# A change to a kernel

A Trainium2 kernel in Tile. Each change is traced through the code before it is run; then its result is given, and at the end why.

## The inputs

From the reference program:

~~~python
D_MODEL = 2048
BATCH = 1
SEQ = 256
DEPTH = 1
HEAD_DIM = 128
DIL_GROUPS = ((128, 1), (512, 4), (2048, 16))
HEADS_PER_DIL_GROUP = 4
N_HEADS_A = HEADS_PER_DIL_GROUP * len(DIL_GROUPS)
N_HEADS_B = 4
WIDTH_A = N_HEADS_A * HEAD_DIM
WIDTH_B = N_HEADS_B * HEAD_DIM
A_OUT = HEADS_PER_DIL_GROUP * HEAD_DIM
D_IN = 3 * WIDTH_A + 3 * WIDTH_B + 2 * D_MODEL
D_FF = 5632
CONV_WIDTH = 3
PLE_DIM = 256
BLOCK = 128
RMS_EPS = 1e-6
ALIBI_MAX = 8.0
kernel_name = 'hybrid_dilated_stickbreak_convffn'
_drawn_inputs = setup_inputs
def setup_inputs(seed: int = 0) -> dict:
    key = jax.random.key(seed)
    ks = jax.random.split(key, 20)
    f32 = jnp.float32
    def nrm(k, shape, scale):
        return jax.random.normal(k, shape, f32) * scale
    def gain(k):
        return 1.0 + 0.05 * jax.random.normal(k, (DEPTH, D_MODEL), f32)
    return {
        'x': nrm(ks[0], (BATCH, SEQ, D_MODEL), 1.0),
        'p': nrm(ks[1], (DEPTH, BATCH, SEQ, PLE_DIM), 1.0),
        'g_mix_pre': gain(ks[2]),
        'w_in': nrm(ks[3], (DEPTH, D_MODEL, D_IN), D_MODEL ** -0.5),
        'w_branch_a': nrm(ks[4], (DEPTH, A_OUT, D_MODEL), A_OUT ** -0.5),
        'w_branch_b': nrm(ks[5], (DEPTH, WIDTH_B, D_MODEL), WIDTH_B ** -0.5),
        'w_out': nrm(ks[6], (DEPTH, D_MODEL, D_MODEL), D_MODEL ** -0.5),
        'g_mix_post': gain(ks[7]),
        'g_ffn_pre': gain(ks[8]),
        'w_up': nrm(ks[9], (DEPTH, D_MODEL, 2 * D_FF), D_MODEL ** -0.5),
        'conv_w': nrm(ks[10], (DEPTH, CONV_WIDTH, 2 * D_FF), CONV_WIDTH ** -0.5),
        'conv_b': nrm(ks[11], (DEPTH, 2 * D_FF), 0.01),
        'w_down': nrm(ks[12], (DEPTH, D_FF, D_MODEL), D_FF ** -0.5),
        'g_ffn_post': gain(ks[13]),
        'w_ple_in': nrm(ks[14], (DEPTH, PLE_DIM, D_MODEL), PLE_DIM ** -0.5),
        'w_ple_gate': nrm(ks[15], (DEPTH, D_MODEL, D_MODEL), D_MODEL ** -0.5),
    }
def setup_inputs(seed=0):
    import zlib
    import numpy as np
    out = dict(_drawn_inputs(seed))
    spreads = {}
    factors = {'conv_b': 7.201}
    for name, (base, spread) in spreads.items():
        noise = np.random.default_rng([zlib.crc32(name.encode()), seed]).standard_normal(out[name].shape)
        drawn = base * np.exp(spread * noise) if base else spread * noise
        out[name] = __import__('jax').numpy.asarray(drawn.astype(out[name].dtype))
    for name, factor in factors.items():
        out[name] = (out[name] * factor).astype(out[name].dtype)
    return out
~~~

## The kernel

This version passes the check below. Parts that the changes do not touch are left out, as marked.

~~~python
import math
from contextlib import ExitStack
import concourse.bass as bass
import concourse.tile as tile
from concourse import mybir
from concourse._compat import with_exitstack
F32 = mybir.dt.float32
F32R = mybir.dt.float32r
AF = mybir.ActivationFunctionType
OP = mybir.AluOpType
PSUM = bass.MemoryType.PSUM
T = 256
D = 2048
KT = D // 128
DH = 128
NS = 4
NFF = 44
NQ = 4
QT = NFF // NQ
WA, WB = 12, 4
EPS = 1e-6
LNEXP = "natural_log_exp_and_others"
NEG = -1.0e30
NRAW = 5
NSPL = 7
FIRST = 4
HEAD = 7
EARLY = 8
WARM = 8
LATE = 2
PAIRS = 4
DROWS = 10
DSUM = {"down": DROWS // 2, "pg": 2}
SETTLE = dict(even=8, turned=9)
TURNED = {("qk", s, 1): 3 for s in (2, 3)}
TURNED |= {("qk", 1, c): n for c, n in ((0, 1), (1, 2), (2, 2), (3, 2), (4, 3))}
STEPS = [(11, 15)] + [(1, 3, 3, 11, 11, 15)] * 3
PACE = {1: (1, 1, 2, 2), 2: (2,), 3: (2,)}
def _plan():
    plan = []
    def add(key, cols, nk, runs=None):
        plan.append((key, cols, runs or [list(range(nk))]))
    def paired(pairs):
        return [(4 * half + c, k) for a, b in pairs for half, k in ((0, a), (1, b), (0, b), (1, a)) for c in range(4)]
    def whole(ks):
        return [(c, k) for k in ks for c in range(8)]
    single = [[k] for k in range(KT)]
    q0 = {"q": (0, 3 * WA), "k": (WA, 3 * WA + WB), "v": (2 * WA, 3 * WA + 2 * WB)}
    def head(kind, s, c):
        return ("w_in", q0[kind][0] + c * NS + s if c < 3 else q0[kind][1] + s)
# ... lines 51 to 99 left out
def _pairs(group):
    key = group[0]
    if key[0] == "gates" or key[:2] == ("pairs", "pg"):
        return PAIRS
    return DROWS // 2 if key[0] == "pairs" else 0
def _plain():
    return [k for k in range(KT) if k % 8 >= PAIRS]
def _order(group):
    _, cols, runs = group
    if isinstance(runs[0], tuple):
        return runs
    return [(c, k) for run in runs for c in range(len(cols)) for k in run]
@with_exitstack
def hybrid_block_kernel(ctx: ExitStack, tc: tile.TileContext, head, gx, pT, convp, bias, masks, gains, w, out):
    nc = tc.nc
    PE, DVE, ACT = nc.tensor, nc.vector, nc.scalar
    keep = ctx.enter_context(tc.tile_pool(name="keep", bufs=1))
    wraw = ctx.enter_context(tc.tile_pool(name="wraw", bufs=NRAW))
    wsp = ctx.enter_context(tc.tile_pool(name="wsp", bufs=NSPL))
    tmp = ctx.enter_context(tc.tile_pool(name="tmp", bufs=1))
    ctx.enter_context(tc.manual_schedule())
    def f(ap):
        return ap.bitcast(F32)
    def scope(name, **kw):
        st = ExitStack()
        return st, st.enter_context(tc.tile_pool(name=name, bufs=1, reuse_waits="tile", **kw))
    NE = EARLY * HEAD // 8
# ... lines 127 to 144 left out
    NI = len(stream)
# ... lines 146 to 159 left out
    raw, hi, lo = {}, {}, {}
    at = {"load": 0, "high": 0, "low": 0, "block": 0, "look": 0, "grow": 0, "hold": False}
    def load(i, a=0, b=1024):
        if i in half_raw:
            b = 512
        if i not in raw:
            raw[i] = wraw.tile([128, 1024], F32, name="raw")
        nc.sync.dma_start(raw[i][:, a:b], w[stream[i] - NE][:, a:b])
# ... lines 168 to 173 left out
    def lend(half, acts):
        for n, i in enumerate(lent[2 * half:2 * half + 2]):
            k = KT // 2 + 4 * n
            hi[i], lo[i] = (acts[:, k + j:k + j + 2].rearrange("p a b -> p (a b)") for j in (0, 2))
    def reach(i):
        room = int(at["look"]) + 1
        while i < NI and (room > 0 or i in lent):
            room -= i not in lent
            i += 1
        return i - 1
    def high(i, a=0, b=1024, src=None):
        if i not in hi:
            hi[i] = wsp.tile([128, 1024], F32R, name="hi")
            lo[i] = wsp.tile([128, 1024], F32R, name="lo")
        if i in sums:
            for n, x in enumerate(weight_sums(i)):
                ACT.activation(hi[i][:, n * 512:(n + 1) * 512], x, AF.Copy)
            return
        if i in part:
            b = 512
        ACT.activation(hi[i][:, a:b], raw[i][:, a:b] if src is None else src, AF.Copy)
    def weight_sums(i):
        a, n = sums[i]
        w0, w1 = raw[a], raw[sums_of[a]]
        if i not in raw:
            if n == 0 or a in by_dma:
                x = mps["mp"].tile([128, 2, 512], F32, name="wsum", tag="wsum")
# ... lines 201 to 212 left out
    def add_ahead(*ms):
        for m in ms:
            if m < len(gate_sums):
                k = (4, 12, 0, 8)[m % PAIRS]
                sum_to(gate_sums[m], gh[:, G + k * T:G + (k + 4) * T])
    def sum_to(i, to):
        nc.sync.dma_start(to, w[stream[i] - NE])
        add_to_sums(i, [to[:, :512], to[:, 512:]])
    def add_to_sums(i, to):
        for x in to:
            nc.gpsimd.dma_start(x, w[stream[i] + 1 - NE][:, 512:], accum_op=OP.add)
        raw[i + 1] = to
    def sum_early(n):
        i = early_sums.pop(0)
        if n != 1:
            sum_to(i, mps["mp"].tile([128, 1024], F32, name="tsum", tag=f"hx{n - 1}" if n else "tsum"))
            return
        to = [tmp.tile([128, 512], F32, name="tsum", tag="t", bufs=2) for _ in range(2)]
        for c, x in enumerate(to):
            nc.sync.dma_start(x, w[stream[i] - NE][:, c * 512:(c + 1) * 512])
        add_to_sums(i, to)
    def low(i, a=0, b=1024, src=None):
        if i in sums:
            for n, x in enumerate(raw[i]):
                to = slice(n * 512, (n + 1) * 512)
                DVE.tensor_tensor(lo[i][:, to], x, f(hi[i][:, to]), OP.subtract)
            if sums[i][1] and sums[i][0] in gate_sums:
                add_ahead(gate_sums.index(sums[i][0]) + PAIRS)
            return
        if i in part:
            b = 512
        DVE.tensor_tensor(lo[i][:, a:b], raw[i][:, a:b] if src is None else src, f(hi[i][:, a:b]), OP.subtract)
    waiting, jobs, mps = [], [], {}
    def defer(*stages):
        waiting.append(list(stages))
    def due():
        if waiting:
            jobs.append(waiting.pop(0))
        now = [j.pop(0) for j in jobs]
        jobs[:] = [j for j in jobs if j]
        return now
    def lows(upto):
        while at["low"] < upto:
            low(at["low"])
            at["low"] += 1
        while at["load"] in place and at["load"] < gone[at["low"]] + NRAW:
            load(place[at["load"]])
            at["load"] += 1
# ... lines 261 to 264 left out
        before = at["high"]
# ... lines 266 to 277 left out
    def flush():
        while waiting or jobs:
            now = due()
            for act, _ in now:
                act and act()
            for _, dve in now:
                dve and dve()
    def block(n=1):
        b = at["block"]
        at["block"] = b + n
        i, c = divmod(b, 8)
        if c == 0:
            tick(i)
        return hi[i][:, c * 128:(c + n) * 128], lo[i][:, c * 128:(c + n) * 128]
    def item():
        h, l = block(8)
        return [(h[:, n:n + 512], l[:, n:n + 512]) for n in (0, 512)]
    plan = iter(_plan())
    def group(key):
        g = next(plan)
        assert g[0] == key, (g[0], key)
        k0, k1 = g[2][0][0], g[2][-1][-1]
        return [(c, k - k0, k == k0, k == k1) for c, k in _order(g)]
    def mul(ps, rhs, first, last, turned=False):
        wh, wl = block()
        if turned:
            PE.matmul(ps[:, :T], wl, rhs[:, :T], start=False, stop=False, skip_group_check=True)
        PE.matmul(ps, wh, rhs, start=first, stop=last, skip_group_check=True)
        if not turned:
            PE.matmul(ps[:, :T], wl, rhs[:, :T], start=False, stop=last, skip_group_check=True)
    held = []
    def mul_first(pss, c, rhs, first=True, late=0):
        ps, (wh, wl) = pss[c], block()
        PE.matmul(ps[:, :T], wh, rhs[:, :T], start=first, stop=False, skip_group_check=True)
        PE.matmul(ps[:, :T], wl, rhs[:, :T], start=False, stop=False, skip_group_check=True)
        held.append((ps, wh, rhs))
        while c == len(pss) - 1 and len(held) > late:
            ps, wh, rhs = held.pop(0)
            PE.matmul(ps[:, T:], wh, rhs[:, T:], start=False, stop=False, skip_group_check=True)
    def mul1(ps, rhs, first, last):
        wh, wl = block()
        PE.matmul(ps, wh, rhs[:, :T], start=first, stop=False, skip_group_check=True)
        PE.matmul(ps, wh, rhs[:, T:], start=False, stop=False, skip_group_check=True)
        PE.matmul(ps, wl, rhs[:, :T], start=False, stop=last, skip_group_check=True)
    def mul3(ps, rhs, first=False):
        wh, wl = block()
        for n, (out, w, x) in enumerate(((ps[:, :T], wh, rhs[:, :T]), (ps[:, :T], wl, rhs[:, :T]),
                                         (ps[:, T:], wh, rhs[:, T:]))):
            PE.matmul(out, w, x, start=first and n == 0, stop=False, skip_group_check=True)
    banks = {"of": [], "n": 0}
    def bank():
        pool, bufs = banks["of"][banks["n"] % len(banks["of"])]
        banks["n"] += 1
        return pool.tile([128, 2 * T], F32, name="mm", bufs=bufs)
    def mm(key, src, fn=mul, ps=None, even=0, turned=None, mid=None):
        ps = bank() if ps is None else ps
        for n, (_, k, first, last) in enumerate(group(key)):
            if mid and n in mid:
                mid[n]()
            if fn is mul1 or n < even:
                mul1(ps[:, :T], src[:, k], first, last and fn is mul1)
            else:
                mul(ps, src[:, k], first, last, n == turned)
        return ps
    def both(ps, then):
        t1 = []
        def act():
            t1.append(tmp.tile([128, T], F32, name="t1", bufs=2))
            ACT.activation(t1[0], ps[:, T:], AF.Copy)
        def sum_to(out):
            DVE.tensor_tensor(out, ps[:, :T], t1[0], OP.add)
            return out
        return act, lambda: then(sum_to)
    def temp(name="s", bufs=2):
        return tmp.tile([128, T], F32, name=name, bufs=bufs)
    eps32 = keep.tile([128, 32], F32, name="epsb")
    epsb = eps32[:, :1]
    gh = keep.tile([128, 4 * KT + KT * T], F32, name="gh", tag="gh")
    g, h = gh[:, :4 * KT], gh[:, 4 * KT:].rearrange("p (k t) -> p k t", k=KT)
    u = keep.tile([128, KT, 2 * T], F32R, name="u", tag="u")
    yT = keep.tile([128, 2 * NS, 2 * T], F32R, name="yT", tag="acc")
    sq = keep.tile([128, 2, T], F32, name="sq")
    pTs = keep.tile([128, 2, 2 * T], F32R, name="pTs")
    ones = keep.tile([128, 128], F32R, name="ones")
    R = keep.tile([128, T], F32, name="R")
    cw = keep.tile([128, 2 * NFF, 4], F32, name="cw")
    Rc = keep.tile([128, 16], F32, name="Rc")
    def stats(t):
        return keep.tile([128, 8], F32, name=f"st{t}")
    for t in range(2):
        stats(t)
    def gain(n, k):
        return g[:, n * KT + k:n * KT + k + 1]
    def usplit(dst, k, src, gn=None, low=True):
        ACT.activation(dst[:, k, :T], src, AF.Copy, scale=1.0 if gn is None else gn)
        if low:
            ulow(dst, k, src, gn)
    def ulow(dst, k, src, gn=None):
        if gn is None:
            DVE.tensor_tensor(dst[:, k, T:], src, f(dst[:, k, :T]), OP.subtract)
        else:
            DVE.scalar_tensor_tensor(dst[:, k, T:], src, gn, f(dst[:, k, :T]), op0=OP.mult, op1=OP.subtract)
    def square(src):
        s2 = temp("t", 2)
        ACT.activation(s2, src, AF.Square)
        return s2
    def squares(src, k):
        if k < 2:
            return lambda: ACT.activation(sq[:, k], src[:, k], AF.Square), None
        s2 = []
        return (lambda: s2.append(square(src[:, k])),
                lambda: DVE.tensor_tensor(sq[:, k % 2], sq[:, k % 2], s2[0], OP.add))
    def squares2(src, ks):
        s2 = []
        def act():
            for k in ks:
                s2.append(sq if k == 0 else tmp.tile([128, 2, T], F32, name="s2", bufs=2))
                ACT.activation(s2[-1], src[:, k:k + 2], AF.Square)
        def dve():
            for k, t in zip(ks, s2):
                if k:
                    DVE.tensor_tensor(sq, sq, t, OP.add)
        return act, dve
    def rstd(ps):
        ln = tmp.tile([128, T], F32, name="ln")
        ACT.activation(ln, ps[:, :T], AF.Ln, scale=1.0 / D, bias=epsb)
        ms = tmp.tile([128, T], F32, name="ms")
        DVE.tensor_scalar(ms, ps[:, :T], 1.0 / D, EPS, op0=OP.mult, op1=OP.add)
        y = tmp.tile([128, T], F32, name="y")
        ACT.activation(y, ln, AF.Exp, scale=-0.5)
        DVE.scalar_tensor_tensor(ln, y, -0.5, y, op0=OP.mult, op1=OP.mult)
        DVE.tensor_tensor(ms, ms, ln, OP.mult)
        DVE.scalar_tensor_tensor(R, ms, 1.5, y, op0=OP.add, op1=OP.mult)
    def halves():
        sp = tmp.tile([128, 2 * T], F32R, name="sp", tag="s2", bufs=2)
        DVE.tensor_tensor(sq[:, 0], sq[:, 0], sq[:, 1], OP.add)
        ACT.activation(sp[:, :T], sq[:, 0], AF.Copy)
        DVE.tensor_tensor(sp[:, T:], sq[:, 0], f(sp[:, :T]), OP.subtract)
        return sp
    def total(ps, sp):
        for n in range(2):
            PE.matmul(ps[:, :T], ones, sp[:, n * T:(n + 1) * T], start=n == 0, stop=n == 1)
        rstd(ps)
    Rq = tmp.tile([128, T], F32, name="Rq", tag="ms")
    H = T // 2
    Q, K, V, biases = {}, {}, {}, {}
    ACT.preload_act_table_set(LNEXP)
    NB = HEAD * 128
    G = 4 * KT
    hd_sc, hd = scope("hd")
    hd = hd.tile([128, G + EARLY * (T + NB)], F32, name="hd")
    first_in = hd[:, G:].rearrange("p (k c) -> p k c", k=EARLY)
    def pieces(k):
        cuts = {k * NB, (k + 1) * NB, *(c for c in range(0, EARLY * NB, 1024) if k * NB < c < (k + 1) * NB)}
        cuts = sorted(cuts | ({k * NB + 384} if k < 2 else set()))
        return [(a // 1024, a % 1024, (b - 1) % 1024 + 1, first_in[:, k, T + a - k * NB:T + b - k * NB])
                for a, b in zip(cuts, cuts[1:])]
    DVE.memset(f(ones), 1.0)
    DVE.memset(eps32, EPS)
    def early(k):
        o = G + k * (T + NB)
        cuts = [o if k else 0, o + T + 384, o + T + NB] if k < 2 else [o, o + T + NB]
        for c, d in zip(cuts, cuts[1:]):
            nc.sync.dma_start(hd[:, c:d], head[:, c:d])
    def inputs(a, b):
        nc.sync.dma_start(gh[:, G + a * T:G + b * T], gx[:, G + a * T:G + b * T])
# ... lines 444 to 453 left out
    pm1 = ctx.enter_context(tc.tile_pool(name="pm1", bufs=1, space=PSUM))
# ... lines 455 to 457 left out
    wide = pat.tile([128, 1024], F32, name="S")
    pss += [wide[:, :512], wide[:, 512:], pat.tile([128, 512], F32, name="po")]
    warm = pat.tile([128, 512], F32, name="z")
    def filler(n):
        for _ in range(n):
            PE.matmul(warm[:, :128], f(ones), f(ones), start=True, stop=True)
# ... lines 464 to 490 left out
    for c, k, first, last in todo:
        if c == 0:
            if k == EARLY:
                at["grow"] = 0.5
                defer(*[squares2(h, (j, j + 2)) for j in range(EARLY, KT, 4)])
            if EARLY - 2 <= k < KT - 2:
                usplit(u, k + 2, h[:, k + 2], hd[:, k + 2:k + 3])
# ... lines 498 to 500 left out
        if (c, k) == (3, KT - 2):
            total(pat.tile([128, 2 * T], F32, name="z"), sp)
# ... lines 503 to 517 left out
    mk = ab.tile([128, 4, 128], F32, name="mk")
    ident, keep01, neg = (mk[:, n] for n in range(3))
    tri = ab.tile([128, 128], F32R, name="tri")
    nc.sync.dma_start(mk, masks)
    nc.sync.dma_start(cw, convp)
    def qk_evac(s, c, ps):
        def then(sum_to):
            st, r = (Q, Rq) if c < 4 else (K, R)
            n = "q" if c < 4 else "k"
            if c % 4 == 0:
                st[s] = (ab.tile([128, 4, T], F32, name=n), ab.tile([128, 2, 640 if c < 4 else 896], F32R, name=n + "s"))
            DVE.tensor_tensor(st[s][0][:, c % 4], sum_to(temp()), r, OP.mult)
        def split(lo):
            x, xs = (Q if c < 4 else K)[s]
            a, b, o = split_at("q" if c < 4 else "k", c % 4)
            x, to = x[:, c % 4, a:b], [xs[:, i, o:o + b - a] for i in range(2)]
            if lo:
                DVE.tensor_tensor(to[1], x, f(to[0]), OP.subtract)
            else:
                ACT.activation(to[0], x, AF.Copy)
        defer(both(ps, then), (lambda: split(False), lambda: split(True)))
    def split_at(x, gi):
        if x == "q":
            return (H, T, gi * H) if gi < 3 else (0, T, 3 * H)
        return (0, T, gi * T) if gi < 3 else (0, H, 3 * T)
# ... lines 543 to 546 left out
    qk_evac(0, HEAD, mm(("qk", 0, HEAD), u, ps=pat.tile([128, 512], F32, name="z")))
    defer((lambda: ACT.activation(tri, mk[:, 3], AF.Copy), None))
    pr = bank()
    for t in range(2):
# ... lines 551 to 554 left out
    def v_units(s):
        biases[s] = ab.tile([128, 1152], F32, name="bi")
# ... lines 557 to 569 left out
        V[s] = ab.tile([128, 2, 512], F32R, name="vs"), ab.tile([128, 512], F32, name="v")
        ACT.activation(V[s][0][:, 0], pv[0], AF.Copy, scale=Rc[:, 0:1])
        ACT.activation(V[s][1], pv[1], AF.Copy, scale=Rc[:, 1:2])
        DVE.scalar_tensor_tensor(V[s][0][:, 1], pv[0], Rc[:, 0:1], f(V[s][0][:, 0]), op0=OP.mult, op1=OP.subtract)
    def three(ps, w, x, first, last):
        for n, (i, j) in enumerate(((0, 0), (0, 1), (1, 0))):
            PE.matmul(ps, w[i], x[j], start=first and n == 0, stop=last and n == 2, skip_group_check=True)
    def attention(s):
        (q, qs), (k, ks) = Q[s], K[s]
        def part(x, gi, a, b):
            p, _, o = split_at(x, gi)
            return [(qs if x == "q" else ks)[:, i, o + a - p:o + b - p] for i in range(2)]
        bi = biases[s]
        P = []
        for t in range(2):
            n = 128 * (t + 1)
            ps = pat.tile([128, 1024], F32, name="S")
# ... lines 587 to 592 left out
            e = ab.tile([128, 3 * n], F32, name=f"e{t}")
# ... lines 594 to 601 left out
        ps = pat.tile([128, 512], F32, name="z")
        three(ps[:, :256], part("k", 3, 0, H), part("q", 3, 0, T), True, True)
        PE.matmul(ps[:, 256:384], k[:, 3, 128:], q[:, 3, 128:], start=False, stop=True, skip_group_check=True)
        z = ab.tile([128, 384], F32, name="z")
        l1 = ab.tile([128, 384], F32, name="l1")
# ... lines 607 to 613 left out
        l2 = ab.tile([128, 2, 384], F32R, name="l2", tag="l2")
        ACT.activation(l2[:, 0], l1, AF.Copy)
        DVE.tensor_tensor(l2[:, 1], l1, f(l2[:, 0]), OP.subtract)
        yield
        z2 = []
        def sums():
            ps = pat.tile([128, 512], F32, name="z")
            for c in range(2):
                PE.matmul(ps[:, :384], tri, l2[:, c], start=c == 0, stop=c == 1, skip_group_check=True)
            for c in range(2):
                PE.matmul(ps[:, 128:256], ones, l2[:, c, 256:], start=False, stop=c == 1, skip_group_check=True)
            DVE.tensor_tensor(z, z, ps[:, :384], OP.subtract)
            for c in (0, 256):
                DVE.tensor_tensor(z[:, c:c + 128], z[:, c:c + 128], neg, OP.add)
            ACT.activation(z, z, AF.Exp)
            z2.append(ab.tile([128, 2, T], F32R, name="z2", tag="l2"))
            ACT.activation(z2[0][:, 0], z[:, :T], AF.Copy)
            DVE.tensor_tensor(z2[0][:, 1], z[:, :T], f(z2[0][:, 0]), OP.subtract)
            yield
        pt = [ab.tile([128, 2, 768], F32R, name="pt0"), ab.tile([128, 384], F32, name="pt1")]
        def turned(*kbs):
            for kb in kbs:
                ps = pat.tile([128, 1024], F32, name="S")
# ... lines 637 to 643 left out
                if kb == 0:
                    DVE.tensor_tensor(pt[0][:, 1], ps[:, :3 * w], f(pt[0][:, 0]), OP.subtract)
                yield
        for stage in (sums(), turned(1, 0)) if s else (turned(0), sums(), turned(1)):
            yield from stage
        v, v1 = V[s]
        for b in range(2):
            ps = pat.tile([128, 512], F32, name="z" if b else "po")
# ... lines 652 to 662 left out
    def att_step():
        while stages:
            try:
                next(stages[0])
                return
            except StopIteration:
                stages.pop(0)
# ... lines 670 to 684 left out
    for k in range(2):
        nc.sync.dma_start(pt[k], pT[:, k])
        defer((None, None), (None, None), (lambda k=k: usplit(pTs, k, pt[k], low=False), lambda k=k: ulow(pTs, k, pt[k])))
    def by_token(key, ps, src, at=()):
        assert next(plan)[0] == key
        nk = src.shape[1]
        for k in range(nk):
            wh, wl = block(4)
            for t in range(2):
                xh, xl = (src[:, k, i * T + t * 128:i * T + (t + 1) * 128] for i in range(2))
                PE.matmul(ps[t], xh, wh, start=k == 0, stop=False)
                PE.matmul(ps[t], xh, wl, start=False, stop=False)
                PE.matmul(ps[t], xl, wh, start=False, stop=k == nk - 1)
            for _ in range(at.count(k)):
                yield
    def gate(kind, ps):
        o = mp.tile([128, 2, 4 * 128], F32, name=kind, bufs=1 + (kind == "gb"))
        defer((lambda: [ACT.activation(o[:, t], ps[t], AF.Sigmoid, scale=Rc[:, t:t + 1]) for t in range(2)], None))
        return o
    def times(o, ps, then=None):
        def dve():
            for t in range(2):
                DVE.tensor_tensor(o[:, t], o[:, t], ps[t], OP.mult)
                then and DVE.tensor_tensor(o[:, t], o[:, t], then[:, t], OP.add)
        defer((None, dve))
    def turn_merged(j, o):
        ps = [bank() for _ in range(2)]
# ... lines 712 to 715 left out
        def part(low):
            for n in range(2):
                x, to = ps[n].rearrange("p (a b) -> p a b", a=2), mg[:, j + 2 * n:j + 2 * n + 2]
                if low:
                    DVE.tensor_tensor(to[:, :, T:], x, f(to[:, :, :T]), OP.subtract)
                else:
                    ACT.activation(to[:, :, :T], x, AF.Copy)
        defer((lambda: part(False), lambda: part(True)))
    idt = tmp.tile([128, 128], F32, name="idt", tag="ga", bufs=3)
    ACT.activation(idt, ident, AF.Copy)
# ... lines 726 to 731 left out
    def combine(p):
        ks, y = (p, p + 8), []
        def act():
            y.append(mp.tile([128, 6, 128], F32, name="comb"))
            for n, k in enumerate(ks):
                ACT.activation(y[0][:, 5 - n], h[:, k, :H], AF.Copy, scale=gain(0, k))
        def dve():
            x = y[0]
            DVE.scalar_tensor_tensor(x[:, S3], h[:, ks[0], H:], gain(0, ks[0]), rho, op0=OP.mult, op1=OP.mult)
            DVE.scalar_tensor_tensor(x[:, A22], h[:, ks[1], H:], gain(0, ks[1]), rho, op0=OP.mult, op1=OP.mult)
            DVE.tensor_tensor(x[:, S1], x[:, S3], x[:, A22], OP.subtract)
            DVE.tensor_tensor(x[:, S2], x[:, S1], x[:, 5], OP.subtract)
            DVE.tensor_tensor(x[:, S3], x[:, 5], x[:, S3], OP.subtract)
            DVE.tensor_tensor(x[:, S4], x[:, S2], x[:, S4], OP.add)
            p == PAIRS - 1 and add_ahead(*range(2, PAIRS))
        def split(low):
            for n in range(5):
                if not low:
                    if not halves_of:
                        tag, bufs = spare.pop(0)
                        x = tmp.tile([128, 2, 1 + (tag in ("s2", "t")), 128], F32R, name="sp", tag=tag, bufs=bufs)
                        halves_of.extend(x[:, :, i] for i in range(x.shape[2]))
                    comb[p].append(halves_of.pop(0))
                    ACT.activation(comb[p][n][:, 0], y[0][:, n], AF.Copy)
                else:
                    DVE.tensor_tensor(comb[p][n][:, 1], y[0][:, n], f(comb[p][n][:, 0]), OP.subtract)
        comb.append([])
        defer((act, dve), (lambda: split(False), lambda: split(True)))
    def three_wide(ps, x, w, first=False, last=False):
        for n, (i, j) in enumerate(((0, 0), (0, 1), (1, 0))):
            PE.matmul(ps, x[i], w[j], start=first and n == 0, stop=last and n == 2, skip_group_check=True)
    def gate_groups(j, merged):
# ... lines 764 to 766 left out
        def tokens(k, t):
            return [u[:, k, i * T + t * H:i * T + (t + 1) * H] for i in range(2)]
        for p in range(PAIRS):
# ... lines 770 to 773 left out
            if last:
                ga = mp.tile([128, 2, 512], F32, name="ga")
# ... lines 776 to 785 left out
        gb = mp.tile([128, 2, 512], F32, name="gb", bufs=2)
        r = [Rc[:, t:t + 1] for t in range(2)]
        def add_to(to, ps, t, x, op=OP.add):
            DVE.scalar_tensor_tensor(to, ps, r[t], x, op0=OP.mult, op1=op)
        def sums_dve():
            add_to(gb[:, 0], P6, 0, ga[:, 0])
            add_to(gb[:, 1], P7, 0, gb[:, 0])
            add_to(ga[:, 1], P4, 0, gb[:, 1])
            for n in range(2):
                add_to(gb[:, n], P5, 0, gb[:, n], OP.subtract)
        defer((None, sums_dve))
        c = {(0, 0): P2, (0, 1): P3, (1, 0): bank(), (1, 1): bank()}
        ks = _plain()
        for k in ks:
# ... lines 800 to 803 left out
            if k == ks[4]:
                turn_merged(*merged)
        def ends():
            for n, o in enumerate((ga, gb)):
                for t in range(2):
                    add_to(o[:, t], c[t, n], t, o[:, t])
        defer((None, ends), (lambda: [ACT.activation(o, o, AF.Sigmoid) for o in (ga, gb)], None))
        return ga, gb
    merged = None
    for j in range(0, KT, 4):
        if j:
            ga, gb = gate_groups(j, merged)
        else:
            for kind in ("ga", "gb"):
# ... lines 818 to 820 left out
                if kind == "ga":
# ... lines 822 to 830 left out
                    mg = mp.tile([128, KT, 2 * T], F32R, name="mg")
                    ga = gate("ga", ps)
                    rho = tmp.tile([128, H], F32, name="rho", tag="y")
# ... lines 834 to 849 left out
    u2 = keep.tile([128, KT, 2 * T], F32R, name="u2", tag="u")
    lend(0, u2)
    ACT.preload_act_table_set(LNEXP)
    mix = keep.tile([128, KT, T], F32, name="mix", tag="acc")
    def several(key, n, src, turned=(), even=0, at=None, mid=None):
        pss = [bank() for _ in range(n)]
        for i, (c, k, first, last) in enumerate(group(key)):
            if i == at:
                mid()
            if i < even:
                mul3(pss[c], src[:, k], first)
            else:
                mul(pss[c], src[:, k], first, last, i in turned)
        return pss
    def out_evac(j, ps):
        defer(both(ps, lambda sum_to: sum_to(mix[:, j])), squares(mix, j), scaled(mix, j, 1))
    def scaled(src, j, gi):
        return lambda: ACT.activation(src[:, j], src[:, j], AF.Copy, scale=gain(gi, j)), None
    def square_sum(last):
        DVE.tensor_tensor(sq[:, 0], sq[:, 0], sq[:, 1], OP.add)
        s2 = square(last)
        DVE.tensor_tensor(sq[:, 0], sq[:, 0], s2, OP.add)
# ... lines 872 to 884 left out
    def e_cols(half, after):
        pse, n = [], 0
        for c in range(2):
            assert next(plan)[0] == ("e", 2 * half + c)
            pse += [bank() for _ in range(2)]
            for k in range(2):
                wh, wl = block(4)
                for t in range(2):
                    three_wide(pse[2 * c + t], cut(pTs, k, t), (wh, wl), k == 0, k == 1)
                    n += 1
                    after(n)
        return pse
    def cut(src, k, t):
        return [src[:, k, i * T + t * H:i * T + (t + 1) * H] for i in range(2)]
    def turn(src, dst):
# ... lines 900 to 906 left out
        def scale(n, a=0, b=2):
            if a == 0:
                ts[n] = tmp.tile([128, 2, T], F32, name="ts", tag="s2", bufs=2)
            k = 2 * n
            by = R if b - a == 1 else R.unsqueeze(1).to_broadcast([128, 2, T])
            to = (ts[n][:, a], src[:, k + a]) if b - a == 1 else (ts[n], src[:, k:k + 2])
            DVE.tensor_tensor(*to, by, OP.mult)
        def add(n, a=0, b=2):
            k = 2 * n
            if b - a == 1:
                DVE.tensor_tensor(h[:, k + a], h[:, k + a], ts[n][:, a], OP.add)
            else:
                DVE.tensor_tensor(h[:, k:k + 2], h[:, k:k + 2], ts[n], OP.add)
            for k in range(k + a, k + b):
                usplit(dst, k, h[:, k], gn[k], low=False)
        def rest(k):
            ulow(dst, k, h[:, k], gn[k])
        def keep_e(n):
            c, t = divmod(n, 2)
            ACT.activation(hx[c][:, t], pse[n], AF.Copy)
        def ahead():
            lows(at["high"])
            high(at["high"])
            at["high"] += 1
        keep_e(0)
        ahead()
        SINGLE = 4
# ... lines 934 to 936 left out
        scale(1)
        rest(0)
        add(1)
        rest(1)
        scale(2)
        for c, k, first, last in group("up"):
            if c == 0:
                if k % 2 == 0:
                    n = k // 2 + 1
                    if n < KT // 2:
                        rest(2 * n)
                        n + 1 < KT // 2 and add(n + 1)
                        rest(2 * n + 1)
                        n + 2 < KT // 2 and scale(n + 2)
                if 1 < k < 5:
# ... lines 952 to 960 left out
    def residual():
        return [fp.tile([128, 2, 512], F32, name="hx", tag=f"hx{n}") for n in range(4)]
    hx = residual()
    idf = fp.tile([128, 128], F32, name="idf")
# ... lines 965 to 967 left out
    dram = ctx.enter_context(tc.tile_pool(name="dram", bufs=1, space=bass.MemoryType.DRAM))
    e0 = dram.tile([128, 2, D // 2], F32, name="e0")
    h1 = dram.tile([128, 2, D], F32, name="h1")
    for n in range(2):
        nc.sync.dma_start(e0[:, :, n * 512:(n + 1) * 512], hx[n])
    ff = keep.tile([128, 2, D], F32, name="ff", tag="acc")
    ft = fp.tile([128, QT, 2 * T], F32R, name="ft", tag="ft")
    cpad = fp.tile([128, 4, T + 2], F32, name="cpad", tag="cpad")
    DVE.memset(cpad[:, :, 0:2], 0.0)
    conv, mixed = {}, {}
    def mixing(ps):
        x = keep.tile([128, PAIRS, 2, 4, H], F32R, name="mixed", tag="gh")
        for p in range(ps):
            mixed[p] = x[:, p] if p < PAIRS else fp.tile([128, 2, 4, H], F32R, name="mixed4", tag="hx0")
    def parts(n, k1, k2):
        y = []
        def sums():
            y.append(tmp.tile([128, 4, H], F32, name="y4", tag="s2", bufs=2))
            DVE.tensor_tensor(y[0][:, 0], k1[:, H:], k2[:, H:], OP.subtract)
            DVE.tensor_tensor(y[0][:, 1], y[0][:, 0], k1[:, :H], OP.subtract)
            DVE.tensor_tensor(y[0][:, 2], k1[:, :H], k1[:, H:], OP.subtract)
            DVE.tensor_tensor(y[0][:, 3], y[0][:, 1], k2[:, :H], OP.add)
        def high():
            ACT.activation(mixed[n][:, 0], y[0], AF.Copy)
        def low():
            DVE.tensor_tensor(mixed[n][:, 1], y[0], f(mixed[n][:, 0]), OP.subtract)
        return sums, high, low
    def up_evac(n, ps):
        c = cpad[:, n % 4]
        y = conv[n] = tmp.tile([128, T], F32, name=f"cv{n % 2}", tag=("ga", "gb")[n % 2], bufs=LATE + 1)
# ... lines 998 to 1000 left out
        def act2():
            if n % 2:
                ACT.activation(a, a, AF.Gelu_apprx_tanh)
            ACT.activation(y, c[:, 2:], AF.Identity, scale=cw[:, n, 2:3], bias=cw[:, n, 3:4])
        def dve2():
            DVE.scalar_tensor_tensor(y, c[:, 1:T + 1], cw[:, n, 1:2], y, op0=OP.mult, op1=OP.add)
            DVE.scalar_tensor_tensor(y, c[:, 0:T], cw[:, n, 0:1], y, op0=OP.mult, op1=OP.add)
            if n % 2:
                DVE.tensor_tensor(a, a, y, OP.mult)
        st = [(act_sum, dve_sum), (act2, dve2)]
        if n % 2:
            paired = t % 2 and t < DROWS
            sums, high, low = parts(t // 2, conv[n - 3], a) if paired else (None, None, None)
            def lower():
                ulow(ft, t, a)
                paired and sums()
            st.append((lambda: usplit(ft, t, a, low=False), lower))
            if paired:
                st.append((high, low))
        defer(*st)
    def home(c0):
        def go():
            pt = [bank() for _ in range(2)]
            for t in range(2):
                for k in range(4):
                    PE.transpose(pt[t][:, k * 128:(k + 1) * 128], h[:, c0 + k, t * H:(t + 1) * H], idf)
            defer((lambda: [ACT.activation(hx[c0 // 4][:, t], pt[t], AF.Copy) for t in range(2)], None))
        return go
    def strassen(key, src, pairs, before, after, p1_to):
        assert next(plan)[0] == key
        bk = {}
        def add(name, x, w, last=False):
            first = name not in bk
            if first:
                bk[name] = bank()
            three_wide(bk[name], x, w, first, last)
        def plains(ks):
            for k in ks:
                w2 = item()
                for t in range(2):
                    for n in range(2):
                        add((t, n), cut(src, k, t), w2[n], k == after[-1])
        plains(before)
        for p, (k1, k2) in enumerate(pairs):
            last = p == len(pairs) - 1
            s = [[mixed[p][:, i, n] for i in range(2)] for n in range(4)]
            w11, w22 = item()
            add(1, cut(src, k1, 0), w11, last)
            if last:
                ACT.activation(p1_to, bk[1], AF.Copy)
            add((0, 1), s[3], w22)
            q, t3 = item()
            add(5, s[0], q, last)
            add(7, s[2], t3, last)
            t2, t4 = item()
            add((1, 0), cut(src, k2, 1), t4)
            add(6, s[1], t2, last)
            w21, _ = item()
            add((0, 0), cut(src, k2, 0), w21)
        yield bk
        plains(after)
        yield bk
    def quarter(c0):
        return {(t, n): ff[:, t, c0 + n * 512:c0 + (n + 1) * 512] for t in range(2) for n in range(2)}
    def join_first(o, bk):
        DVE.tensor_tensor(o[0, 1], bk[6], o[0, 0], OP.add)
    def join(o, bk):
        tt = DVE.tensor_tensor
        tt(o[1, 0], bk[7], o[0, 1], OP.add)
        tt(o[1, 1], bk[5], o[1, 0], OP.subtract)
        tt(o[0, 1], bk[5], o[0, 1], OP.subtract)
    def join_to(o, bk, x):
        tt = DVE.tensor_tensor
        x2 = tmp.tile([128, 512], F32, name="x2", tag="s2", bufs=2)
        tt(x2, bk[6], x, OP.add)
        tt(o[0, 0], o[0, 0], x, OP.add)
        tt(x, bk[7], x2, OP.add)
        tt(x2, bk[5], x2, OP.subtract)
        tt(o[1, 0], o[1, 0], x, OP.add)
        tt(x, bk[5], x, OP.subtract)
        tt(o[0, 1], o[0, 1], x2, OP.add)
        tt(o[1, 1], o[1, 1], x, OP.add)
    def ends(o, bk):
        for at in ((0, 0), (0, 1), (1, 0), (1, 1)):
            DVE.tensor_tensor(o[at], o[at], bk[at], OP.add)
    def pad():
        assert next(plan)[0] == "pad"
        at["block"] += 4
    def four(key, ps, src, late=None, by=2, split=0):
        assert next(plan)[0] == key
        nk = src.shape[1]
        got = []
        for k in range(nk):
            if k == nk - 6 and late:
                late()
            got.append(block(4))
            if k < nk - by:
                for t in range(2):
                    three_wide(ps[t], cut(src, k, t), got[k], k == 0)
        for t in range(2):
            whole = nk - split * t
            for k in range(nk - by, whole):
                three_wide(ps[t], cut(src, k, t), got[k], False, k == nk - 1)
            for a in (0, 256):
                for k in range(whole, nk):
                    three_wide(ps[t][:, a:a + 256], cut(src, k, t), [x[:, a:a + 256] for x in got[k]], False, k == nk - 1)
    keys = [("up", n) for n in range(2 * NFF)]
    def mid():
        total(bank(), sp)
        ACT.preload_act_table(AF.Gelu_apprx_tanh)
        for n, ps in enumerate(pss):
            up_evac(n, ps)
    at["grow"] = 1
    defer(*[squares2(h, (k, k + 2)) for k in range(0, KT, 4)])
    for n in range(FIRST, FIRST + 2):
        pss.append(mm(keys[n], u2, mid={3: home(8 * (n - FIRST)), 11: home(8 * (n - FIRST) + 4)}))
    flush()
    sp = halves()
    for n in range(4):
        nc.sync.dma_start(h1[:, :, n * 512:(n + 1) * 512], hx[n])
    mixing(DROWS // 2)
    sm = tmp.tile([128, 2, 16], F32, name="sm", tag="ln")
    ss, base, neg, ln, ms, y1, rs = sm[:, :, :4], *(sm[:, :, n:n + 1] for n in range(4, 10))
    def square_to(t, n):
        junk = tmp.tile([128, 512], F32, name="junk", tag="s2", bufs=2)
        ACT.activation(junk, ff[:, t, n * 512:(n + 1) * 512], AF.Square, accum_out=ss[:, t, n:n + 1])
    def weigh(t, n):
        o = ff[:, t, n * 512:(n + 1) * 512]
        DVE.tensor_tensor(o, o, g3[:, n * 512:(n + 1) * 512], OP.mult)
    def squared(ns):
        defer((lambda: [square_to(t, n) for n in ns for t in range(2)],
               lambda: 0 in ns and [weigh(t, 0) for t in range(2)]))
    AHEAD = (0, 1, 4, 7, 10)[:DROWS // 2]
    for q in range(NQ):
        for n in range(max(len(pss), q * 2 * QT), (q + 1) * 2 * QT):
            settle = n in (len(pss), q * 2 * QT)
            ps = mm(keys[n], u2, **SETTLE if settle else {}, mid={3: mid} if n == len(pss) else None)
            up_evac(n, ps)
            at_n = n - max(len(pss), q * 2 * QT) - 2
            at_n in AHEAD and sum_early(AHEAD.index(at_n))
        end = q == NQ - 1
        if end:
            u3 = keep.tile([128, KT, 2 * T], F32R, name="u3", tag="u")
            lend(1, u3)
        def plain(c):
            ps = [bank() for _ in range(2)]
            def hold():
                lows(lent[-1] + 1)
                at["hold"] = True
            last = end and c == 3
            four(("down", q, 4 * c), ps, ft, *((hold, 4) if last else ()))
            q == 0 and pad()
            if last:
                return ps
            def evac(low, ps=ps, q=q, c=c):
                for t in range(2):
                    to = ff[:, t, c * 512:(c + 1) * 512]
                    if low == (q > 0):
                        if q == 0:
                            ACT.activation(to, ps[t], AF.Copy)
                        else:
                            DVE.tensor_tensor(to, to, ps[t], OP.add)
            defer((lambda: evac(False), lambda: evac(True)))
        q == 0 and plain(2)
        o = quarter(0)
        x = o[0, 0] if q == 0 else tmp.tile([128, 512], F32, name="x1", tag="s2", bufs=2)
        s = strassen(("pairs", "down", q), ft, [(r, r + 1) for r in range(0, DROWS, 2)], [], range(DROWS, QT), x)
        bk = next(s)
        q == 0 and join_first(o, bk)
        defer((None, (lambda bk=bk, o=o: join(o, bk)) if q == 0 else lambda bk=bk, o=o, x=x: join_to(o, bk, x)))
        if end:
            g3 = keep.tile([128, D], F32, name="g3", tag="gh")
            nc.sync.dma_start(g3, gains)
            ACT.preload_act_table_set(LNEXP)
        next(s)
        defer((None, lambda bk=bk, o=o: ends(o, bk)))
        if end:
            hx = residual()
            for n in range(4):
                nc.sync.dma_start(hx[n], h1[:, :, n * 512:(n + 1) * 512])
            squared(range(2))
        q > 0 and plain(2)
        if end:
            squared([2])
        ps = plain(3)
    flush()
    def small(t):
        DVE.scalar_tensor_tensor(ms[:, t], ss[:, t, 3:4], -0.5 / D, neg[:, t], op0=OP.mult, op1=OP.add)
        DVE.scalar_tensor_tensor(ln[:, t], y1[:, t], y1[:, t], ms[:, t], op0=OP.mult, op1=OP.mult)
        DVE.scalar_tensor_tensor(rs[:, t], ln[:, t], 1.5, y1[:, t], op0=OP.add, op1=OP.mult)
    def apply(a, b, ts=range(2)):
        for t in ts:
            x = hx[a // 512][:, t, a % 512:a % 512 + b - a]
            DVE.scalar_tensor_tensor(x, ff[:, t, a:b], rs[:, t], x, op0=OP.mult, op1=OP.add)
    DVE.tensor_reduce(base, ss[:, :, :3], axis=mybir.AxisListType.X, op=OP.add)
    DVE.tensor_scalar(base, base, 1.0 / D, EPS, op0=OP.mult, op1=OP.add)
    DVE.tensor_scalar(neg, base, -0.5, None, op0=OP.mult)
    for t in range(2):
        to = ff[:, t, 3 * 512:]
        DVE.tensor_tensor(to, to, ps[t], OP.add)
        square_to(t, 3)
        ACT.activation(ln[:, t], ss[:, t, 3:4], AF.Ln, scale=1.0 / D, bias=base[:, t])
        ACT.activation(y1[:, t], ln[:, t], AF.Exp, scale=-0.5)
        t == 0 and small(t)
    apply(0, 256, [0])
    small(1)
    apply(0, 256, [1])
    lows(at["high"])
    ee = fp.tile([128, 2 * D + 3 * 512], F32, name="ee", tag="ft")
    xs = [ee[:, 2 * D + n * 512:2 * D + (n + 1) * 512] for n in range(3)]
    xs.append(fp.tile([128, 512], F32, name="xs", tag="cpad"))
    ee = ee[:, :2 * D].rearrange("p (t c) -> p t c", t=2)
    nc.sync.dma_start(ee[:, :, :D // 2], e0)
    turned = {}
    def turn_back(n):
        turned[n] = bank()
        for k in range(2):
            for t in range(2):
                a = (2 * n + k) % 4 * 128
                PE.transpose(turned[n][:, k * T + t * H:k * T + (t + 1) * H], hx[n // 2][:, t, a:a + 128], idf)
    def high3(n):
        x, to = turned[n].rearrange("p (a b) -> p a b", a=2), u3[:, 2 * n:2 * n + 2]
        ACT.activation(to[:, :, :T], x, AF.Copy)
    def save3(n):
        n < PAIRS and ACT.activation(xs[n], turned[n], AF.Copy)
    def low3(n):
        x, to = turned[n].rearrange("p (a b) -> p a b", a=2), u3[:, 2 * n:2 * n + 2]
        DVE.tensor_tensor(to[:, :, T:], x, f(to[:, :, :T]), OP.subtract)
    def mixture(n):
        return parts(n, xs[n][:, :T], xs[n][:, T:])
    def ahead():
        lows(at["high"])
        high(at["high"])
        at["high"] += 1
    def after(n):
        if n == 6:
            turn_back(0)
    pse = e_cols(1, after)
    def keep_e(n):
        c, t = divmod(n, 2)
        ACT.activation(ee[:, t, D // 2 + c * 512:D // 2 + (c + 1) * 512], pse[n], AF.Copy)
    high3(0)
    low3(0)
    apply(256, 512)
    keep_e(0)
    save3(0)
    ps = [bank() for _ in range(2)]
    assert next(plan)[0] == ("pg", 0)
    later = {4: lambda: [weigh(t, 2) for t in range(2)], 6: lambda: [weigh(t, 3) for t in range(2)]}
# ... lines 1250 to 1277 left out
    def finish(spans):
        for t, a, b in spans:
            o = ff[:, t, a:b]
            DVE.tensor_tensor(o, o, ee[:, t, a:b], OP.mult)
            for c in range(a, b, 512):
                x = min(b - c, 512)
                to = ff[:, t, c:c + x]
                DVE.tensor_tensor(to, to, hx[c // 512][:, t, c % 512:c % 512 + x], OP.add)
            nc.sync.dma_start(out[:, t, a:b], o)
    def sigmoid(ps, c, ts=range(2)):
        for t in ts:
            ACT.activation(ff[:, t, c * 512:(c + 1) * 512], ps[t], AF.Sigmoid)
    defer((lambda ps=ps: sigmoid(ps, 0), None))
    for n in range(2, PAIRS):
        made.append(mixture(n))
        defer((None, made[n][0]), made[n][1:])
    o = quarter(512)
    s = strassen(("pairs", "pg"), u3, [(2 * p, 2 * p + 1) for p in range(PAIRS)], range(8, 14), range(14, KT),
                 o[0, 0])
    bk = next(s)
    join_first(o, bk)
    defer((None, lambda bk=bk, o=o: join(o, bk)))
    next(s)
    defer((None, lambda bk=bk, o=o: ends(o, bk)))
    defer((None, lambda: finish([(t, 0, 512) for t in range(2)])))
    for t in range(2):
        defer((lambda t=t: ACT.activation(ff[:, t, 512:1536], ff[:, t, 512:1536], AF.Sigmoid),
               lambda t=t: finish([(t, 512, 1536)])))
    ps = [bank() for _ in range(2)]
# ... lines 1307 to 1315 left out
_OUT = (128, 2, D)
# ... lines 1317 to 1359 left out
_ORDER = ["head", "gx", "pT", "convp", "bias", "masks", "gains", "w"]
def kernel(**inputs):
# ... lines 1362 to 1366 left out
    args = [nc.dram_tensor(f"in_{n}", arrays[n].shape, F32, kind="ExternalInput").ap() for n in _ORDER]
    o = nc.dram_tensor("out_0", _OUT, F32, kind="ExternalOutput").ap()
# ... lines 1369 to 1374 left out
~~~

## The check

Each version is built for the chip and then run in the instruction-level simulator with its race detector on. The run must end, and the outputs must be finite and agree with the reference within bounds. A version can fail by a data race, a semaphore race, a deadlock, NaN or inf, wrong values, a read of memory that it has not written, or a refusal by the build. The simulator fills memory that was never written with NaN and refuses most reads of bytes that still belong to an earlier tile. Tile gives a tile its slot at its first write; tiles of one tag take their slots in the order in which the code first writes them, while other ready work may be reordered; a deadlock over slots is found when the kernel is built.

## Change 1, to the kernel above

~~~diff
--- before.py
+++ after.py
@@ -1072,14 +1072,18 @@
     def join_to(o, bk, x):
         tt = DVE.tensor_tensor
         x2 = tmp.tile([128, 512], F32, name="x2", tag="s2", bufs=2)
-        tt(x2, bk[6], x, OP.add)
-        tt(o[0, 0], o[0, 0], x, OP.add)
-        tt(x, bk[7], x2, OP.add)
-        tt(x2, bk[5], x2, OP.subtract)
-        tt(o[1, 0], o[1, 0], x, OP.add)
-        tt(x, bk[5], x, OP.subtract)
-        tt(o[0, 1], o[0, 1], x2, OP.add)
-        tt(o[1, 1], o[1, 1], x, OP.add)
+        def banks_free():
+            tt(x2, bk[6], x, OP.add)
+            tt(o[0, 0], o[0, 0], x, OP.add)
+            tt(x, bk[7], x2, OP.add)
+            tt(x2, bk[5], x2, OP.subtract)
+        def rest():
+            tt(o[1, 0], o[1, 0], x, OP.add)
+            tt(x, bk[5], x, OP.subtract)
+            tt(o[0, 1], o[0, 1], x2, OP.add)
+            tt(o[1, 1], o[1, 1], x, OP.add)
+        defer((None, banks_free))
+        defer((None, rest))
     def ends(o, bk):
         for at in ((0, 0), (0, 1), (1, 0), (1, 1)):
             DVE.tensor_tensor(o[at], o[at], bk[at], OP.add)
@@ -1166,14 +1170,19 @@
         x = o[0, 0] if q == 0 else tmp.tile([128, 512], F32, name="x1", tag="s2", bufs=2)
         s = strassen(("pairs", "down", q), ft, [(r, r + 1) for r in range(0, DROWS, 2)], [], range(DROWS, QT), x)
         bk = next(s)
-        q == 0 and join_first(o, bk)
-        defer((None, (lambda bk=bk, o=o: join(o, bk)) if q == 0 else lambda bk=bk, o=o, x=x: join_to(o, bk, x)))
+        if q == 0:
+            join_first(o, bk)
+            defer((None, lambda bk=bk, o=o: join(o, bk)))
         if end:
             g3 = keep.tile([128, D], F32, name="g3", tag="gh")
             nc.sync.dma_start(g3, gains)
             ACT.preload_act_table_set(LNEXP)
         next(s)
-        defer((None, lambda bk=bk, o=o: ends(o, bk)))
+        if q == 0:
+            defer((None, lambda bk=bk, o=o: ends(o, bk)))
+        else:
+            ends(o, bk)
+            join_to(o, bk, x)
         if end:
             hx = residual()
             for n in range(4):
~~~

### Trace

1. Diff, in order.
 - Hunk 1a: `join_to` keeps the `x2` tile() call (tag `"s2"`, bufs=2, `[128, 512]`), but its eight DVE operations become two closures. `banks_free` reads PSUM `bk[6]`, `bk[7]`, `bk[5]`; `rest` reads `bk[5]` once more.
 - Hunk 1b: `join_to` queues the closures itself with two single-stage `defer` calls.
 - Hunk 2a: for `q == 0`, `join_first` and the deferred `join` stay; for q = 1, 2, 3 nothing is queued before the second `next(s)`.
 - Hunk 2b: for q > 0, `ends(o, bk)` is issued at once after `next(s)`, then `join_to(o, bk, x)` is called. The buffers are `ff` columns 0..1023, `x1`, `x2` and seven bank tiles.

2. Arithmetic for q > 0. `ends` does `o[at] += bk[at]` for four blocks. `join_to` also only adds into `o`: `o[0,0] += x`, then `o[1,0]`, `o[0,1]`, `o[1,1]`. With x = P1, the first closure leaves o00 += P1, x2 = P6+P1, x = P7+P6+P1, x2 = P5-(P6+P1) or its opposite sign, by operand order; the subtraction line is unchanged. `rest` then uses x before overwriting it: o10 += x, x = bk5 - x, o01 += x2, o11 += x. That is the old sequence cut after line four, and nothing between the closures writes x or x2 unless another job does (step 6). Moving `ends` in front changes only the rounding of a three-term sum. `o` holds earlier quarters' sums before either runs, because `x` is not `o[0, 0]` for q > 0.

3. Is `ff` settled when the immediate `ends` reads it? For q=1 the writers are q=0's `join` and `ends`, queued before q=0's `plain(3)`. `due` pops one waiting job per call in FIFO order. `ft` for q=1 comes from `up_evac` jobs queued later, and the matmuls of q=1's strassen read that `ft`, so the older single-stage jobs were issued first. For q=2 and q=3 the same holds with `banks_free` and `rest`, queued before the next ups.

4. Does the immediate `ends` block DVE in a cycle? It waits for PE to finish the plain item: `range(DROWS, QT)` is only k=10. Those matmuls read `ft[:, 10]`, written by the last up's `usplit` and `ulow`, third stage of its job. They also read lo weights, written by DVE. For right values both must be written before the code reads them, so `ulow` and the lo write precede the matmul, hence `ends`, on DVE. A subtler case: could a bank taken by strassen still belong to an up whose `dve_sum` is queued behind `ends`? The last up is n = 22q+21, odd, feeding t=10. Its third stage was issued before the k=10 matmuls, so its first stage was too, and every earlier job started earlier in the FIFO. All up banks therefore have their reads ahead of `ends`. For q > 0 no `plain(2)` precedes the strassen, so no other evacuation is queued behind. No cycle arises.

5. Banks. `add` opens them in the order 1, (0,1), 5, 7, (1,0), 6, (0,0), then (1,1) in the plain item: eight live names, and 2 MiB of PSUM has eight banks by the Trainium skill's PSUM page. The next `bank()` pair, for `plain(2)`, follows the ring to the tiles of 1 and (0,1). Tile 1's only reader is the ACT copy into `x`, already issued; (0,1) is read by `ends`, already issued. Suspicion: bank 5 is read in `rest` too, despite the name `banks_free`. `plain(2)` consumes 11 × 4 = 44 blocks, crossing five or six items of 8; the two jobs at the queue head go out in the first two `due` calls if `tick` calls it each time. The body of `tick` is left out. Even with a slower pace, PE's first write to that bank waits for the DVE reads, and those reads wait only on strassen matmuls already issued, not on `plain(3)`. DVE work queued ahead of them could be the evacuation of `plain(2)` only if it overtook them, and the FIFO forbids that. Tile orders the same-bank pairs of two engines within a tensor, so no unordered collision appears.

6. Tag `s2`, two slots. `x1` is first written by the ACT copy in the last pair; `x2` is first written in `banks_free`. Earlier y4 tiles belong to t = 1, 3, 5, 7, 9. Their `high` and `low` must be issued before the pairs read `mixed[0..4]`, so both slots can be freed before `x1` and `x2`. Could another s2 tile come between? For q = 1, 2 the next is a y4 in the next quarter's ups, queued later. For q = 3 it is `junk` from `squared(range(2))`, queued after `rest`. With single stages, a call runs `banks_free`, a later call `rest`, a later one `squared`. Even if all waited until `flush`, the order remains. `junk` needs a slot that x1 or x2 frees after `rest`, already issued on DVE. The code order of first writes stays x1, x2, junk. `sum_early` uses tags `tsum`, `t` and `hx*`, not s2.

7. The end quarter. `squared` reads `ff` columns 0..1023 on ACT and then `weigh(t, 0)` scales columns 0..511 on DVE. Both must follow the finished sum: `ends` is issued immediately, the closures come earlier in the queue, and the tracked `ff` accesses give the cross-engine waits. `g3` on tag `gh` replaces `mixed`, whose last readers are the pair matmuls, issued before it; neither closure touches it. `hx` loads take tags with no reader in the moved code. The number of queued jobs is unchanged (join+ends became two closures), only one item later; `at["hold"]` may affect `tick`, unseen, but the printed `flush()` drains everything before `tensor_reduce(base, ...)`.

8. Python binding and legality. `banks_free` and `rest` close over parameters of their own `join_to` call, so later q cannot rebind them. The q=0 lambdas keep `bk=bk, o=o`. Each DVE operation has at most one PSUM input (`bk[...]` beside `x`, `x2` or `o` in SBUF), as the Trainium skill's PSUM page requires. No operand shape changes and no space is added.

9. Weighing. The riskiest new access is the immediate `ends` on DVE, waiting for the k=10 item; it closes because those matmuls read `ft[:, 10]`, which for right values forces every up evacuation ahead of it. The second `bk[5]` read in `rest` closes by the FIFO and by slot waits. The residual doubt is the unseen `tick` and bank ring. The forecast is that the version runs to the end with correct values.

Verdict before the run: it passes the check (chance of passing: 88 in 100).

### Result

The version passed the check. It also gave the right result on a Trainium2 chip.

## Why change 1 passed

A near version deadlocked:

~~~text
DeadlockException: Deadlock detected!
Tile junk_12893 (needed by I-12894, InstActivation from kernel.py::1129) is waiting for a slot of tag 's2' of pool 'tmp' (bufs=2); all of that tag's slots are held by x1_12575, x2_12860.
Tile raw_12929 (needed by I-12930, InstDMACopy from kernel.py::167) is waiting for a slot of tag 'raw' (without tag= or offset=, a tile's tag is its name) of pool 'wraw' (bufs=5); all of that tag's slots are held by raw_12817, raw_12829, raw_12841, raw_12875, raw_12905.
If the tiles on a line above must be live at the same time, raise bufs= for their tag or give some of them another tag.
  line 1377, in kernel: with tile.TileContext(nc) as tc:
~~~

From that version to this one:

~~~diff
--- before.py
+++ after.py
@@ -1083,5 +1083,6 @@
             tt(o[0, 1], o[0, 1], x2, OP.add)
             tt(o[1, 1], o[1, 1], x, OP.add)
-        return (None, banks_free), (None, rest)
+        defer((None, banks_free))
+        defer((None, rest))
     def ends(o, bk):
         for at in ((0, 0), (0, 1), (1, 0), (1, 1)):
@@ -1182,5 +1183,5 @@
         else:
             ends(o, bk)
-            defer(*join_to(o, bk, x))
+            join_to(o, bk, x)
         if end:
             hx = residual()
~~~

The tightest place is the last quarter. `x1` and `x2` hold both slots of tag `"s2"`, and `squared(range(2))` soon queues an ACT write of `junk`, which needs one. `rest` is the last user of `x1` and `x2`, so it must be issued first.

The lines `defer((None, banks_free))` and `defer((None, rest))` ensure this. `due` starts only one waiting job per call, so successive calls give `banks_free`, then `rest`, then the squares.

The near version passed both pairs to one `defer`, making one job of two stages. On the second call, `now = [j.pop(0) for j in jobs]` takes `rest` together with the first stage of `squared`. `flush` shows every act running before any dve, so `junk` is written in the code before `rest`. The message agrees: `junk` waits on `s2`, held by `x1` and `x2`. The wait for a `raw` slot is likely a consequence. The rule is from the code and the message: the last user of the slot that the next tile of the tag needs must be issued before that tile is written, where that user also waits for that write or for work behind it.

The early `ends` is safe because the up evacuations precede the matmuls it waits on. The chip result was right too.

The trace in hindsight. Step 6 decided it, with the correct order `banks_free`, `rest`, `squared`, and its claim that the order survives until `flush` is borne out by the printed `due`.

Step 3 is false in "the writers are q=0's `join` and `ends`": the ACT copy into `o[0, 0]` and `join_first` into `o[0, 1]` also write there, both issued at once. Step 5 is false in "those reads wait only on strassen matmuls": `banks_free` also needs ACT's copy into `x`, already issued.

Step 5's return to bank tiles 1 and (0,1) guessed at a ring set up in left-out lines, and step 4's t=10 rested on left-out `up_evac` lines. The pass settles the doubts about `tick` and the ring for this version.

To carry over. When deferred work that last uses a tag's slots is split, check in the job runner whether its later stage shares a round with a following job whose ACT stage first writes a tile of that tag. Separate one-stage jobs and one two-stage job give different issue orders.
